# A change to a kernel

A Trainium2 kernel in Tile for eight cores. Each change is traced through the code before it is run; then its result is given, and at the end why.

## The inputs

From the reference program:

~~~python
D_MODEL = 1024
BATCH = 1
SEQ = 1024
DEPTH = 1
DEC_BATCH = 1
DEC_SEQ = 4096
PAST_LEN = 128
HEAD_DIM = 64
N_HEADS = 8
KV_HEADS = 2
GROUP = N_HEADS // KV_HEADS
D_ATTN = N_HEADS * HEAD_DIM
D_KV = KV_HEADS * HEAD_DIM
D_CONV = D_MODEL // 2
CONV_GROUPS = 8
D_MIX = D_ATTN + D_CONV
WINDOW = 128
BLOCK = 128
KEY_SPAN = BLOCK + 2 * WINDOW
CONV_K = 31
CONV_PAD = (CONV_K - 1) // 2
PROJ_WIDTH = D_ATTN + 2 * D_KV + D_ATTN + 2 * D_CONV + D_CONV
SPLITS = (D_ATTN, D_ATTN + D_KV, D_ATTN + 2 * D_KV, 2 * D_ATTN + 2 * D_KV,
          2 * D_ATTN + 2 * D_KV + 2 * D_CONV)
EPS = 1e-6
NEG = -1e30
kernel_name = "hymba_swa_conformer_encoder"
_drawn_inputs = setup_float32
def setup_float32(seed: int = 0) -> dict:
    key = jax.random.key(0)
    ks = jax.random.split(key, 12)
    f32 = jnp.float32
    x_prompt = jax.random.normal(ks[0], (BATCH, SEQ, D_MODEL), f32)
    x_sample = jax.random.normal(ks[1], (DEC_BATCH, DEC_SEQ, D_MODEL), f32)
    norm_g = 1.0 + 0.02 * jax.random.normal(ks[2], (DEPTH, D_MODEL), f32)
    w_in = jax.random.normal(ks[3], (DEPTH, D_MODEL, PROJ_WIDTH), f32) * D_MODEL ** -0.5
    attn_sink = 0.5 * jax.random.normal(ks[4], (DEPTH, N_HEADS), f32)
    dw_w = jax.random.normal(ks[5], (DEPTH, CONV_K, D_CONV), f32) * CONV_K ** -0.5
    dw_b = 0.02 * jax.random.normal(ks[6], (DEPTH, D_CONV), f32)
    conv_ln_g = 1.0 + 0.02 * jax.random.normal(ks[7], (DEPTH, D_CONV), f32)
    conv_ln_b = 0.02 * jax.random.normal(ks[8], (DEPTH, D_CONV), f32)
    w_out = jax.random.normal(ks[9], (DEPTH, D_MIX, D_MODEL), f32) * D_MIX ** -0.5
    final_g = 1.0 + 0.02 * jax.random.normal(ks[10], (D_MODEL,), f32)
    return {"x_prompt": x_prompt, "x_sample": x_sample, "norm_g": norm_g, "w_in": w_in,
            "attn_sink": attn_sink, "dw_w": dw_w, "dw_b": dw_b, "conv_ln_g": conv_ln_g,
            "conv_ln_b": conv_ln_b, "w_out": w_out, "final_g": final_g}
def setup_float32(seed=0):
    import zlib
    import numpy as np
    out = dict(_drawn_inputs(seed))
    spreads = {}
    factors = {'norm_g': 6.787,
     'attn_sink': 8.0,
     'dw_b': 18.662,
     'conv_ln_g': 34.932,
     'conv_ln_b': 35.617,
     'final_g': 8.497}
    for name, (base, spread) in spreads.items():
        noise = np.random.default_rng([zlib.crc32(name.encode()), seed]).standard_normal(out[name].shape)
        drawn = base * np.exp(spread * noise) if base else spread * noise
        out[name] = __import__('jax').numpy.asarray(drawn.astype(out[name].dtype))
    for name, factor in factors.items():
        out[name] = (out[name] * factor).astype(out[name].dtype)
    return out
def setup_inputs():
    return {k: jnp.asarray(v).astype(jnp.bfloat16) for k, v in setup_float32(0).items()}
~~~

## The kernel

This version passes the check below.

~~~python
import numpy as np
from concourse import bass, mybir
from concourse.libnrt import PhysicalAddress
from concourse.replica_groups import get_dma_mask_from_physical, logical_to_physical_core_id
BF = mybir.dt.bfloat16
F32 = mybir.dt.float32
ACT = mybir.ActivationFunctionType
ALU = mybir.AluOpType
D = 1024
NB = 5
T = NB * 128
EPS = 1e-6
SEG = (0, 544)
PADT = 704
GROUPS = [list(range(8))]
def input_shard_spec():
    ax = ("core_a", "core_b", "hbm")
    return {"x_prompt": (None, ax, None), "x_sample": (None, ax, None)}
def _tables():
    q = np.arange(128)[:, None]
    j = np.arange(384)[None, :]
    dist = np.abs(q - j + 128)
    far = np.where(dist <= 128, dist, 1e33).astype(np.float32)
    stack = (np.arange(128)[:, None] % 32 == np.arange(32)[None, :]).astype(np.float32)
    ident = np.eye(128, dtype=np.float32)
    edge = np.zeros((8, 2), np.float32)
    edge[0, 0] = 1e33
    edge[7, 1] = 1e33
    return ident, far, stack, edge
def kernel(tc, ins, outs):
    nc = tc.nc
    V, G, A, PE, SP = nc.vector, nc.gpsimd, nc.scalar, nc.tensor, nc.sync
    ident_np, far_np, stack_np, edge_np = _tables()
    ident_d = nc.inline_tensor(ident_np, "k_ident")
    far_d = nc.inline_tensor(far_np, "k_far")
    stack_d = nc.inline_tensor(stack_np, "k_stack")
    edge_d = nc.inline_tensor(edge_np, "k_edge")
    w_in = ins["w_in"][0]
    w_out_d = ins["w_out"][0]
    pid = nc.partition_id()
    from contextlib import ExitStack
    with ExitStack() as top:
        a = top.enter_context(tc.sbuf_pool(name="a", bufs=1))
        ov = top.enter_context(tc.sbuf_pool(name="ov", bufs=1))
        wk = top.enter_context(tc.sbuf_pool(name="wk", bufs=2))
        psum = top.enter_context(tc.psum_pool(name="ps", bufs=2))
        top.enter_context(tc.manual_schedule(engines={nc.gpsimd.engine}))
        x = a.tile([128, NB, D], BF, name="x")
        mixT = a.tile([128, 8, T], BF, name="mixT")
        w_out = a.tile([128, 8, D], BF, name="w_out")
        fg = a.tile([128, D], BF, name="fg")
        ident = a.tile([128, 128], BF, name="ident")
        mhalf = a.tile([128, 8], F32, name="mhalf")
        gate = a.tile([128, 8, T], BF, name="gate")
        qT = a.tile([128, 4, T], BF, name="qT")
        kv = a.tile([128, 2, 9, 128], BF, name="kv")
        h2 = a.tile([128, 4, PADT], BF, name="h2")
        def over(shape, dt, name, offset):
            return ov.tile(shape, dt, name=name, offset=offset)
        hT = over([128, 8, T], BF, "hT", 75264)
        identf = over([128, 128], F32, "identf", 74752)
        kvr = over([128, 10, 768], BF, "kvr", 54272)
        her = over([128, 10, 256], BF, "her", 16384)
        dw = over([32, 512], BF, "dw", 72704)
        V.memset(dw[:], 0.0)
        A.dma_start(out=identf[:], in_=ident_d[:, :])
        ng = a.tile([128, 8], BF, name="ng")
        G.dma_start(out=ng[:], in_=ins["norm_g"][0].rearrange("(k p) -> p k", p=128))
        for tb in range(4):
            SP.dma_start(out=x[:, tb, :], in_=ins["x_sample"][0, tb * 128:(tb + 1) * 128, :])
        SP.dma_start(out=x[:, 4, :], in_=ins["x_prompt"][0])
        w = {}
        offs = {"kv": (512, 256, 16384), "u": (1280, 1024, 0), "ga": (768, 512, 37888), "q": (0, 512, 21504),
                "gc": (2304, 512, 46080)}
        for name, (c0, n, off) in offs.items():
            w[name] = over([128, 8, n], BF, "w_" + name, off)
        pieces = [("q", 0, 512, 4), ("u", 512, 512, 2), ("u", 0, 512, 2), ("ga", 0, 512, 4),
                  ("gc", 0, 512, 8)]
        SP.dma_start(out=w["kv"][:], in_=w_in[:, 512:768].rearrange("(k p) n -> p k n", p=128))
        SP.dma_start(out=dw[0:31, :], in_=ins["dw_w"][0])
        prm = a.tile([128, 3, 4], BF, name="prm")
        for i, nm in enumerate(("dw_b", "conv_ln_g", "conv_ln_b")):
            SP.dma_start(out=prm[:, i, :], in_=ins[nm][0].rearrange("(b p) -> p b", p=128))
        sinkb = a.tile([128, 8], BF, name="sinkb")
        SP.dma_start(out=sinkb[:], in_=ins["attn_sink"][0:1, :].broadcast_to([128, 8]))
        stackf = a.tile([128, 32], F32, name="stackf")
        SP.dma_start(out=stackf[:], in_=stack_d[:, :])
        far = over([128, 384], F32, "far", 69632)
        SP.dma_start(out=far[:], in_=far_d[:, :])
        for name, h, m, kk in pieces:
            c0 = offs[name][0]
            for k in range(0, 8, kk):
                SP.dma_start(out=w[name][:, k:k + kk, h:h + m],
                             in_=w_in[k * 128:(k + kk) * 128, c0 + h:c0 + h + m].rearrange("(k p) n -> p k n", p=128))
        SP.dma_start(out=w_out[:], in_=w_out_d.rearrange("(k p) n -> p k n", p=128))
        V.memset(mhalf[:], -0.5)
        for s in (0, 9):
            V.memset(kvr[:, s, :], 0.0)
        V.memset(h2[:, :, 542:544], 0.0)
        V.memset(h2[:, :, 702:704], 0.0)
        he = a.tile([128, 4, 4, 16], BF, name="he")
        V.memset(he[:], 0.0)
        onesm = a.tile([128, 128], BF, name="onesm")
        V.memset(onesm[:], 1.0 / 512)
        ones1 = a.tile([128, 128], BF, name="ones1")
        V.memset(ones1[:], 1.0)
        V.tensor_copy(ident[:], identf[:])
        ngf = a.tile([128, 8], F32, name="ngf")
        V.tensor_copy(ngf[:], ng[:])
        ss = a.tile([128, NB], F32, name="ss")
        rr = a.tile([128, NB], F32, name="rr")
        kp = psum.tile([128, 512], F32, name="kp", tag="s", bufs=3)
        vp = psum.tile([128, 512], F32, name="vp", tag="s", bufs=3)
        kvp = psum.tile([128, 2, 128], F32, name="kvp", tag="s", bufs=3)
        xn, tp = {}, {}
        def square(tb):
            junk = wk.tile([128, D], BF, name="junk", tag="t1")
            A.activation(junk[:], x[:, tb, :], ACT.Square, scale=1.0 / 32, accum_out=ss[:, tb:tb + 1])
            G.tensor_scalar(ss[:, tb:tb + 1], ss[:, tb:tb + 1], EPS, 0.0, ALU.add, ALU.add)
            G.tensor_tensor(rr[:, tb:tb + 1], ss[:, tb:tb + 1], mhalf[:, 0:1], ALU.pow)
        def normed(tb):
            xn[tb] = wk.tile([128, D], BF, name="xn", tag="t2")
            V.tensor_scalar(xn[tb][:], x[:, tb, :], rr[:, tb:tb + 1], None, ALU.mult)
            tp[tb] = psum.tile([128, 8, 128], BF, name="tp", tag="t")
            for k in range(8):
                PE.transpose(tp[tb][:, k, :], xn[tb][:, k * 128:(k + 1) * 128], ident[:])
        def moved(tb):
            tok = slice(tb * 128, (tb + 1) * 128)
            V.tensor_tensor(hT[:, :, tok], tp[tb][:], ngf[:].unsqueeze(2).broadcast_to([128, 8, 128]), ALU.mult)
        def keys(tb):
            tok = slice(tb * 128, (tb + 1) * 128)
            ko = kp[:, tok] if tb < 4 else kvp[:, 0, :]
            vo = vp[:, tok] if tb < 4 else kvp[:, 1, :]
            for k in range(8):
                PE.matmul(ko, w["kv"][:, k, 0:128], hT[:, k, tok], start=k == 0, stop=k == 7)
            for k in range(8):
                PE.matmul(vo, hT[:, k, tok], w["kv"][:, k, 128:256], start=k == 0, stop=k == 7)
        with tc.manual_schedule(engines={nc.vector.engine, nc.tensor.engine}):
            for tb in range(NB):
                square(tb)
            normed(0)
            normed(1)
            for tb in range(NB):
                moved(tb)
                if tb + 2 < NB:
                    normed(tb + 2)
                keys(tb)
        A.copy(kv[:, 0, 1:5, :].rearrange("p b t -> p (b t)"), kp[:])
        A.copy(kv[:, 1, 1:5, :].rearrange("p b t -> p (b t)"), vp[:])
        A.copy(kv[:, :, 7, :], kvp[:])
        kve = a.tile([128, 2, 3, 128], BF, name="kve")
        edge = a.tile([128, 2], F32, name="edge")
        G.dma_start(out=edge[:], in_=edge_d[bass.ds(pid, 1), :].broadcast_to([128, 2]))
        G.dma_start(out=fg[:], in_=ins["final_g"][None, :].broadcast_to([128, D]))
        for e, s in enumerate((7, 4, 1)):
            V.tensor_copy(kve[:, :, e, :], kv[:, :, s, :])
        with tc.collective(replica_groups=GROUPS, shared_outs=[kvr[:]], sems=1) as cc:
            inc = cc.remote_dma_broadcast_einops(kvr[:, 1:9, :], kve[:].rearrange("p a b c -> p (a b c)"),
                                                 remote_sem=cc.sems[0], repeat="R p f -> S p R f")
            cc.wait_inc(cc.sems[0], inc, acquire=[kvr[:]])
        wq2 = over([128, 8, 4, 2, 64], BF, "wq2", 29696)
        for g in range(2):
            V.tensor_copy(wq2[:, :, :, g, :], w["q"][:, :, g * 256:(g + 1) * 256].rearrange("p k (i n) -> p k i n", i=4))
        prmf = a.tile([128, 3, 4], F32, name="prmf")
        hprm = a.tile([128, 3, 4], F32, name="hprm")
        sink = a.tile([128, 8], F32, name="sink")
        nsink = a.tile([128, 8], F32, name="nsink")
        stack = a.tile([128, 32], BF, name="stack")
        wst = a.tile([128, 16, 8], BF, name="wst")
        wc = a.tile([128, 128, 32], BF, name="wc")
        bias = [over([128, 8, 384], BF, "bias0", 85504), over([128, 8, 384], BF, "bias1", 91648),
                a.tile([128, 8, 384], BF, name="bias2"), a.tile([128, 8, 384], BF, name="bias3")]
        def build_bias(v):
            fv = far
            if v:
                fv = over([128, 384], F32, "farv%d" % v, 71168)
                G.tensor_copy(fv[:], far[:])
                if v & 1:
                    G.tensor_scalar(fv[:, 0:128], far[:, 0:128], edge[:, 0:1], 0.0, ALU.add, ALU.add)
                if v & 2:
                    G.tensor_scalar(fv[:, 256:384], far[:, 256:384], edge[:, 1:2], 0.0, ALU.add, ALU.add)
            for h in range(8):
                G.tensor_scalar(bias[v][:, h, :], fv[:], -(2.0 ** -(h + 1)), 0.0, ALU.mult, ALU.add)
        def params():
            V.tensor_copy(prmf[:], prm[:])
            V.tensor_scalar(hprm[:], prm[:], 0.5, None, ALU.mult)
            V.tensor_copy(sink[:], sinkb[:])
            V.tensor_scalar(nsink[:], sinkb[:], -1.0, None, ALU.mult)
            V.tensor_copy(stack[:], stackf[:])
            dwT = over([32, 16, 32], BF, "dwT", 73728)
            V.transpose(dwT[:].rearrange("p a b -> p (a b)"), dw[:])
            for j in range(4):
                V.tensor_scalar(wst[32 * j:32 * j + 32, :, :], dwT[:, :, j::4], 0.5, None, ALU.mult)
            G.tensor_tensor(wc[:], stack[:].unsqueeze(1).broadcast_to([128, 128, 32]),
                            wst[:].rearrange("p a k -> p (a k)").unsqueeze(2).broadcast_to([128, 128, 32]), ALU.mult)
            build_bias(0)
            build_bias(1)
        def banks(tags):
            while True:
                yield from tags
        def proj(wt, c0, big, small, wait=None):
            for k in range(8):
                lhsT = wt[:, k, c0:c0 + 128]
                PE.matmul(big, lhsT, hT[:, k, 0:512], start=k == 0, stop=k == 7)
                PE.matmul(small, lhsT, hT[:, k, 512:640], start=k == 0, stop=k == 7)
                yield
        BUFS = {"m": 2, "p": 1, "s": 3, "t": 2}
        def bank(tag):
            return psum.tile([128, 512], F32, name="bk_" + tag, tag=tag, bufs=BUFS[tag])
        def gates(nm, tags):
            pp = bank("p")
            o = 0 if nm == "ga" else 4
            for i in range(4):
                pb = bank(next(tags))
                yield from proj(w[nm], i * 128, pb[:], pp[:, i * 128:(i + 1) * 128])
                tg = wk.tile([128, 512], BF, name="tg")
                A.activation(tg[:], pb[:], ACT.Tanh, scale=0.5)
                V.scalar_tensor_tensor(gate[:, o + i, 0:512], tg[:], 1.0, pb[:], ALU.add, ALU.mult)
            tg = wk.tile([128, 512], BF, name="tg")
            A.activation(tg[:], pp[:], ACT.Tanh, scale=0.5)
            V.scalar_tensor_tensor(gate[:, o:o + 4, 512:640], tg[:].rearrange("p (i t) -> p i t", i=4), 1.0,
                                   pp[:].rearrange("p (i t) -> p i t", i=4), ALU.add, ALU.mult)
        def drain(gen):
            for _ in gen:
                pass
        tags = banks(("m", "t", "s"))
        params()
        qp = bank("p")
        for i in range(4):
            qb = bank(next(tags))
            drain(proj(wq2[:].rearrange("p k i g n -> p k (i g n)"), i * 128, qb[:], qp[:, i * 128:(i + 1) * 128]))
            A.mul(qT[:, i, 0:512], qb[:], 0.125)
        A.mul(qT[:, :, 512:640], qp[:].rearrange("p (i t) -> p i t", i=4), 0.125)
        bias_of = (bias[1], bias[0], bias[0], bias[2], bias[3])
        def attention(tb, fill, gated=True):
            bt = bias_of[tb]
            s0 = tb if tb < 4 else 6
            tok = slice(tb * 128, (tb + 1) * 128)
            nm_ = wk.tile([128, 8], F32, name="nm_")
            sm = wk.tile([128, 8], F32, name="sm")
            av = wk.tile([128, 8, 64], F32, name="av", bufs=1)
            def scores(i):
                ps = []
                for g in range(2):
                    sp_ = psum.tile([128, 384], F32, name="sp_", tag="s", bufs=3)
                    PE.matmul(sp_[:], qT[64 * g:64 * g + 64, i, tok],
                              kv[64 * g:64 * g + 64, 0, s0:s0 + 3, :].rearrange("p a t -> p (a t)"),
                              start=True, stop=True)
                    ps.append(sp_)
                out = []
                for g in range(2):
                    h = 4 * g + i
                    V.tensor_tensor_reduce(ps[g][:], ps[g][:], bt[:, h, :], -1.0, nsink[:, h:h + 1],
                                           ALU.add, ALU.min, nm_[:, h:h + 1])
                    p = wk.tile([128, 384], BF, name="p", bufs=4)
                    A.activation(p[:], ps[g][:], ACT.Exp, bias=nm_[:, h:h + 1], scale=-1.0, accum_out=sm[:, h:h + 1])
                    out.append(p)
                return out
            nxt = scores(0)
            yield fill
            for i in range(4):
                cur = nxt
                if i < 3:
                    nxt = scores(i + 1)
                yield fill
                ptv = psum.tile([128, 512], F32, name="ptv", tag="t", bufs=2)
                pt = ptv[:].bitcast(BF)
                for g in range(2):
                    for kb in range(3):
                        c = (g * 3 + kb) * 128
                        PE.transpose(pt[:, c:c + 128], cur[g][:, kb * 128:(kb + 1) * 128], ident[:])
                pts = wk.tile([128, 2, 3, 128], BF, name="pts")
                (V.tensor_copy if i % 2 else A.copy)(pts[:].rearrange("p g k t -> p (g k t)"), pt[:, 0:768])
                yield fill
                for g in range(2):
                    for kb in range(3):
                        PE.matmul(ptv[:, 384 + 64 * g:448 + 64 * g], pts[:, g, kb, :],
                                  kv[:, 1, s0 + kb, 64 * g:64 * g + 64], start=kb == 0, stop=kb == 2)
                A.copy(av[:, i::4, :], ptv[:, 384:512].rearrange("p (g d) -> p g d", g=2))
            es = wk.tile([128, 8], F32, name="es")
            V.tensor_tensor(es[:], nm_[:], sink[:], ALU.add)
            A.activation(es[:], es[:], ACT.Exp)
            den = wk.tile([128, 8], F32, name="den")
            V.tensor_tensor(den[:], es[:], sm[:], ALU.add)
            V.tensor_scalar(den[:], den[:], 0.5, None, ALU.mult)
            rd = wk.tile([128, 8], F32, name="rd")
            V.reciprocal(rd[:], den[:])
            ao = wk.tile([128, 8, 64], BF, name="ao")
            (V if tb in (0, 4) else G).tensor_tensor(ao[:], av[:], rd[:].unsqueeze(2).broadcast_to([128, 8, 64]), ALU.mult)
            yield 2 * fill
            aoT = psum.tile([128, 4, 128], BF, name="aoT", tag="t", bufs=2)
            for i in range(4):
                PE.transpose(aoT[:, i, :], ao[:].rearrange("p h d -> p (h d)")[:, i * 128:(i + 1) * 128], ident[:])
            if gated:
                V.tensor_tensor(mixT[:, 0:4, tok], aoT[:], gate[:, 0:4, tok], ALU.mult)
            else:
                V.tensor_copy(mixT[:, 0:4, tok], aoT[:])
        hc = over([128, 4, T], BF, "hc", 69632)
        def conv():
            pp = bank("p")
            for b in range(4):
                pb = bank("m")
                for k in range(8):
                    for q in range(4):
                        PE.matmul(pb[32 * q:32 * q + 32, :], wc[:, (4 * b + q) * 8 + k, :],
                                  st[:, b, q, 4 * k:4 * k + 512], start=k == 0, stop=k == 7, tile_position=(0, 32 * q))
                    for q in range(4):
                        PE.matmul(pp[32 * q:32 * q + 32, b * 128:(b + 1) * 128], wc[:, (4 * b + q) * 8 + k, :],
                                  st[:, b, q, 544 + 4 * k:544 + 4 * k + 128], start=k == 0, stop=k == 7,
                                  tile_position=(0, 32 * q))
                    if k % 2:
                        yield
                A.activation(hc[:, b, 0:512], pb[:], ACT.Identity, bias=prmf[:, 0, b:b + 1])
                A.activation(hc[:, b, 512:640], pp[:, b * 128:(b + 1) * 128], ACT.Identity, bias=prmf[:, 0, b:b + 1])
        rbs = a.tile([128, T], BF, name="rbs")
        def conv_norm():
            mb, mp = bank("m"), bank("t")
            for b in range(4):
                PE.matmul(mb[:], onesm[:], hc[:, b, 0:512], start=b == 0, stop=b == 3)
                PE.matmul(mp[:, 0:128], onesm[:], hc[:, b, 512:640], start=b == 0, stop=b == 3)
            yield
            V.tensor_tensor(hc[:, :, 512:640], hc[:, :, 512:640], mp[:, 0:128].unsqueeze(1).broadcast_to([128, 4, 128]),
                            ALU.subtract)
            sq = over([128, 4, T], BF, "sq", 33792)
            for b in range(4):
                V.tensor_tensor(hc[:, b, 0:512], hc[:, b, 0:512], mb[:], ALU.subtract)
                (A.activation(sq[:, b, :], hc[:, b, :], ACT.Square) if b % 2 == 0 else
                 G.tensor_tensor(sq[:, b, :], hc[:, b, :], hc[:, b, :], ALU.mult))
                for _ in range(4):
                    yield
            var = bank("t")
            for tb in range(NB):
                for b in range(4):
                    PE.matmul(var[:, tb:tb + 1], sq[:, b, tb * 128:(tb + 1) * 128], onesm[:, 0:1],
                              start=b == 0, stop=b == 3)
            ve = a.tile([128, NB], F32, name="ve")
            V.tensor_scalar(ve[:], var[:, 0:NB], EPS, None, ALU.add)
            rs = a.tile([128, NB], F32, name="rs")
            G.tensor_tensor(rs[:], ve[:], mhalf[:, 0:NB], ALU.pow)
            for _ in range(6):
                yield
            rb, rp = bank("m"), bank("t")
            for tb in range(NB):
                dg = wk.tile([128, 128], BF, name="dg")
                V.tensor_scalar(dg[:], ident[:], rs[:, tb:tb + 1], None, ALU.mult)
                PE.matmul(rb[:, tb * 128:(tb + 1) * 128] if tb < 4 else rp[:, 0:128], ones1[:], dg[:], start=True, stop=True)
            A.copy(rbs[:, 0:512], rb[:])
            A.copy(rbs[:, 512:640], rp[:, 0:128])
        def conv_out():
            for b in range(4):
                z0 = wk.tile([128, T], BF, name="z0", tag="t1")
                V.tensor_tensor(z0[:], hc[:, b, :], rbs[:], ALU.mult)
                tz = wk.tile([128, T], BF, name="tz", tag="t2")
                A.activation(tz[:], z0[:], ACT.Tanh, scale=hprm[:, 1, b:b + 1], bias=hprm[:, 2, b:b + 1])
                V.tensor_scalar(z0[:], z0[:], prmf[:, 1, b:b + 1], prmf[:, 2, b:b + 1], ALU.mult, ALU.add)
                V.tensor_tensor(z0[:], z0[:], gate[:, 4 + b, :], ALU.mult)
                V.scalar_tensor_tensor(mixT[:, 4 + b, :], tz[:], 1.0, z0[:], ALU.add, ALU.mult)
        ev = {1: (0, "e1"), 2: (16384, "e2"), 0: (32768, "e0"), 3: (49152, "e3"), 4: (65536, "e4")}
        cnt = [0]
        P2P = (1, 2, 0, 3, 4)
        last = ExitStack()
        slots = {}
        def open_last():
            for tb in P2P:
                slots[tb] = over([128, 8, D], BF, ev[tb][1], ev[tb][0])
            slots["cc"] = last.enter_context(tc.collective(replica_groups=GROUPS,
                                                           shared_outs=[slots[tb][:] for tb in P2P], sems=len(P2P)))
        def send(tb, o):
            if tb not in P2P:
                every = over([128, 8, D], BF, ev[tb][1], ev[tb][0])
                with tc.collective(replica_groups=GROUPS, shared_outs=[every[:]], sems=1) as cc:
                    inc = cc.remote_dma_broadcast_einops(every[:], o[:], remote_sem=cc.sems[0],
                                                         repeat="R p f -> S p R f")
                    cc.wait_inc(cc.sems[0], inc, acquire=[every[:]])
                return every
            every, cc = slots[tb], slots["cc"]
            sem = cc.sems[P2P.index(tb)]
            for arm in tc.SwitchCoreId([mybir.EngineType.Pool], n=128):
                rank = arm.logical % 8
                root = arm.logical - rank
                dst = [logical_to_physical_core_id(root + r, arm.node_id_4) for r in range(8)]
                to = PhysicalAddress.from_phys(dst[0], node_id=arm.node_id_4)
                masks = [get_dma_mask_from_physical(d, dst[0]) for d in dst]
                cc.remote_dma(every[:, rank, :], o[:], remote_sem=sem, pid=to.pnc, routing_id=to.rid,
                              dma_engine_mask=masks[rank])
                if rank == 0:
                    cc.wait_inc(sem, sum(m.bit_count() for m in masks), acquire=[every[:]])
            return every
        def output(tb):
            n_ = cnt[0] % 2
            cnt[0] += 1
            y = over([128, D], F32, "y%d" % tb, 85504 + 4096 * n_)
            o = over([128, D], BF, "o%d" % tb, 93696 + 2048 * n_)
            s2 = wk.tile([128, 4], F32, name="s2")
            for n in range(2):
                ps = bank("m")
                for k in range(8):
                    PE.matmul(ps[:], mixT[:, k, tb * 128:(tb + 1) * 128], w_out[:, k, n * 512:(n + 1) * 512],
                              start=k == 0, stop=k == 7)
                    yield
                half = slice(n * 512, (n + 1) * 512)
                V.scalar_tensor_tensor(y[:, half], ps[:], 0.25, x[:, tb, half], ALU.mult, ALU.add)
                junk = wk.tile([128, 512], BF, name="junk2")
                A.activation(junk[:], y[:, half], ACT.Square, scale=1.0 / 32, accum_out=s2[:, n:n + 1])
            V.tensor_scalar(s2[:, 2:3], s2[:, 0:1], s2[:, 1:2], EPS, ALU.add, ALU.add)
            G.tensor_tensor(s2[:, 3:4], s2[:, 2:3], mhalf[:, 0:1], ALU.pow)
            V.scalar_tensor_tensor(o[:], y[:], s2[:, 3:4], fg[:], ALU.mult, ALU.mult)
            every = send(tb, o)
            if tb < 4:
                dst = outs[1][0].rearrange("(r b p) f -> b p r f", r=8, b=4)[tb]
            else:
                dst = outs[0][0].rearrange("(r p) f -> p r f", r=8)
            SP.dma_start(out=dst, in_=every[:], cond=pid == 0)
        def mix(main, filler):
            for n in main:
                for _ in range(n):
                    next(filler, None)
        def both(g1, g2):
            live = [g1, g2]
            while live:
                for g in list(live):
                    if next(g, live) is live:
                        live.remove(g)
                    else:
                        yield 1
        def seq(*gens):
            for g in gens:
                for _ in g:
                    yield 1
        for s in (0, 9):
            V.memset(her[:, s, :], 0.0)
        def conv_in():
            for b in range(4):
                if b % 2 == 0:
                    pp = bank("p")
                    pv = pp[:].rearrange("p (b e t) -> p b e t", b=2, e=2)
                gb, vb = bank("m"), bank("m")
                yield from proj(w["u"], 512 + b * 128, gb[:], pv[:, b % 2, 0, :])
                tg = wk.tile([128, 512], BF, name="tg")
                A.activation(tg[:], gb[:], ACT.Tanh, scale=0.5)
                yield from proj(w["u"], b * 128, vb[:], pv[:, b % 2, 1, :])
                V.scalar_tensor_tensor(h2[:, b, 15:527], tg[:], 1.0, vb[:], ALU.add, ALU.mult)
                if b % 2:
                    tg = wk.tile([128, 512], BF, name="tg")
                    tp_ = tg[:, 0:256].rearrange("p (b t) -> p b t", b=2)
                    A.activation(tp_, pv[:, :, 0, :], ACT.Tanh, scale=0.5)
                    V.scalar_tensor_tensor(h2[:, b - 1:b + 1, 559:687], tp_, 1.0, pv[:, :, 1, :], ALU.add, ALU.mult)
            for e, o in enumerate((559, 15, 687 - 15, 527 - 15)):
                V.tensor_copy(he[:, :, e, 0:15], h2[:, :, o:o + 15])
        coll = ExitStack()
        cc = coll.enter_context(tc.collective(replica_groups=GROUPS, shared_outs=[her[:]], sems=1))
        f = conv_in()
        mix(attention(1, 3, False), f)
        mix(attention(2, 3, False), f)
        drain(f)
        inc = cc.remote_dma_broadcast_einops(her[:, 1:9, :], he[:].rearrange("p a b c -> p (a b c)"),
                                             remote_sem=cc.sems[0], repeat="R p f -> S p R f")
        cc.wait_inc(cc.sems[0], inc, acquire=[her[:]])
        coll.close()
        kvr6 = kvr[:].rearrange("p s (a e t) -> p s a e t", a=2, e=3)
        G.tensor_copy(kv[:, :, 0, :], kvr6[:, bass.ds(pid, 1), :, 1, :].squeeze(1))
        G.tensor_copy(kv[:, :, 6, :], kvr6[:, bass.ds(pid, 1), :, 0, :].squeeze(1))
        G.tensor_copy(kv[:, :, 5, :], kvr6[:, bass.ds(pid + 2, 1), :, 2, :].squeeze(1))
        G.tensor_copy(kv[:, :, 8, :], kvr6[:, bass.ds(pid + 2, 1), :, 0, :].squeeze(1))
        build_bias(2)
        build_bias(3)
        her6 = her[:].rearrange("p s (b e t) -> p s b e t", b=4, e=4)
        G.tensor_copy(h2[:, :, 544:559], her6[:, bass.ds(pid, 1), :, 2, 0:15].squeeze(1))
        G.tensor_copy(h2[:, :, 0:15], her6[:, bass.ds(pid, 1), :, 3, 0:15].squeeze(1))
        G.tensor_copy(h2[:, :, 687:702], her6[:, bass.ds(pid + 2, 1), :, 0, 0:15].squeeze(1))
        G.tensor_copy(h2[:, :, 527:542], her6[:, bass.ds(pid + 2, 1), :, 1, 0:15].squeeze(1))
        st = over([128, 4, 4, PADT], BF, "st", 0)
        for q in range(4):
            for j in range(4):
                (SP if j % 2 else G).dma_start(out=st[32 * j:32 * j + 32, :, q, 0:PADT - 3],
                              in_=h2[32 * q:32 * q + 32, :, j:j + PADT - 3])
        f = gates("ga", banks(("m",)))
        mix(attention(0, 3, False), f)
        drain(f)
        for tb in (1, 2, 0):
            tok = slice(tb * 128, (tb + 1) * 128)
            G.tensor_tensor(mixT[:, 0:4, tok], mixT[:, 0:4, tok], gate[:, 0:4, tok], ALU.mult)
        drain(conv())
        f = both(conv_norm(), gates("gc", banks(("m",))))
        mix(attention(3, 4), f)
        drain(f)
        conv_out()
        open_last()
        drain(output(1))
        f = output(2)
        mix(attention(4, 1), f)
        drain(f)
        for tb in (0, 3, 4):
            drain(output(tb))
        last.close()
~~~

## The check

Each version is built for the chip and then run in the instruction-level simulator with its race detector on. The run must end, and the outputs must be finite and agree with the reference within bounds. A version can fail by a data race, a semaphore race, a deadlock, NaN or inf, wrong values, a read of memory that it has not written, or a refusal by the build. The simulator fills memory that was never written with NaN and refuses most reads of bytes that still belong to an earlier tile. Tile gives a tile its slot at its first write; tiles of one tag take their slots in the order in which the code first writes them, while other ready work may be reordered; a deadlock over slots is found when the kernel is built.

## Change 1, to the kernel above

~~~diff
--- before.py
+++ after.py
@@ -54,9 +54,9 @@
         gate = a.tile([128, 8, T], BF, name="gate")
         qT = a.tile([128, 4, T], BF, name="qT")
         kv = a.tile([128, 2, 9, 128], BF, name="kv")
-        h2 = a.tile([128, 4, PADT], BF, name="h2")
         def over(shape, dt, name, offset):
             return ov.tile(shape, dt, name=name, offset=offset)
+        h2 = over([128, 4, PADT], BF, "h2", 97792)
         hT = over([128, 8, T], BF, "hT", 75264)
         identf = over([128, 128], F32, "identf", 74752)
         kvr = over([128, 10, 768], BF, "kvr", 54272)
@@ -135,7 +135,9 @@
                 PE.matmul(ko, w["kv"][:, k, 0:128], hT[:, k, tok], start=k == 0, stop=k == 7)
             for k in range(8):
                 PE.matmul(vo, hT[:, k, tok], w["kv"][:, k, 128:256], start=k == 0, stop=k == 7)
-        with tc.manual_schedule(engines={nc.vector.engine, nc.tensor.engine}):
+        dve_order = ExitStack()
+        dve_order.enter_context(tc.manual_schedule(engines={nc.vector.engine}))
+        with tc.manual_schedule(engines={nc.tensor.engine}):
             for tb in range(NB):
                 square(tb)
             normed(0)
@@ -149,18 +151,18 @@
         A.copy(kv[:, 1, 1:5, :].rearrange("p b t -> p (b t)"), vp[:])
         A.copy(kv[:, :, 7, :], kvp[:])
         kve = a.tile([128, 2, 3, 128], BF, name="kve")
+        for e, s in enumerate((7, 4, 1)):
+            V.tensor_copy(kve[:, :, e, :], kv[:, :, s, :])
+        wq2 = over([128, 8, 4, 2, 64], BF, "wq2", 29696)
+        for g in range(2):
+            V.tensor_copy(wq2[:, :, :, g, :], w["q"][:, :, g * 256:(g + 1) * 256].rearrange("p k (i n) -> p k i n", i=4))
         edge = a.tile([128, 2], F32, name="edge")
         G.dma_start(out=edge[:], in_=edge_d[bass.ds(pid, 1), :].broadcast_to([128, 2]))
         G.dma_start(out=fg[:], in_=ins["final_g"][None, :].broadcast_to([128, D]))
-        for e, s in enumerate((7, 4, 1)):
-            V.tensor_copy(kve[:, :, e, :], kv[:, :, s, :])
         with tc.collective(replica_groups=GROUPS, shared_outs=[kvr[:]], sems=1) as cc:
             inc = cc.remote_dma_broadcast_einops(kvr[:, 1:9, :], kve[:].rearrange("p a b c -> p (a b c)"),
                                                  remote_sem=cc.sems[0], repeat="R p f -> S p R f")
             cc.wait_inc(cc.sems[0], inc, acquire=[kvr[:]])
-        wq2 = over([128, 8, 4, 2, 64], BF, "wq2", 29696)
-        for g in range(2):
-            V.tensor_copy(wq2[:, :, :, g, :], w["q"][:, :, g * 256:(g + 1) * 256].rearrange("p k (i n) -> p k i n", i=4))
         prmf = a.tile([128, 3, 4], F32, name="prmf")
         hprm = a.tile([128, 3, 4], F32, name="hprm")
         sink = a.tile([128, 8], F32, name="sink")
@@ -191,10 +193,9 @@
             V.transpose(dwT[:].rearrange("p a b -> p (a b)"), dw[:])
             for j in range(4):
                 V.tensor_scalar(wst[32 * j:32 * j + 32, :, :], dwT[:, :, j::4], 0.5, None, ALU.mult)
+        def build_wc():
             G.tensor_tensor(wc[:], stack[:].unsqueeze(1).broadcast_to([128, 128, 32]),
                             wst[:].rearrange("p a k -> p (a k)").unsqueeze(2).broadcast_to([128, 128, 32]), ALU.mult)
-            build_bias(0)
-            build_bias(1)
         def banks(tags):
             while True:
                 yield from tags
@@ -225,6 +226,9 @@
                 pass
         tags = banks(("m", "t", "s"))
         params()
+        dve_order.close()
+        for v in range(3):
+            build_bias(v)
         qp = bank("p")
         for i in range(4):
             qb = bank(next(tags))
@@ -295,7 +299,7 @@
                 V.tensor_tensor(mixT[:, 0:4, tok], aoT[:], gate[:, 0:4, tok], ALU.mult)
             else:
                 V.tensor_copy(mixT[:, 0:4, tok], aoT[:])
-        hc = over([128, 4, T], BF, "hc", 69632)
+        hc = over([128, 4, T], BF, "hc", 97792)
         def conv():
             pp = bank("p")
             for b in range(4):
@@ -308,8 +312,7 @@
                         PE.matmul(pp[32 * q:32 * q + 32, b * 128:(b + 1) * 128], wc[:, (4 * b + q) * 8 + k, :],
                                   st[:, b, q, 544 + 4 * k:544 + 4 * k + 128], start=k == 0, stop=k == 7,
                                   tile_position=(0, 32 * q))
-                    if k % 2:
-                        yield
+                    yield
                 A.activation(hc[:, b, 0:512], pb[:], ACT.Identity, bias=prmf[:, 0, b:b + 1])
                 A.activation(hc[:, b, 512:640], pp[:, b * 128:(b + 1) * 128], ACT.Identity, bias=prmf[:, 0, b:b + 1])
         rbs = a.tile([128, T], BF, name="rbs")
@@ -346,15 +349,16 @@
                 PE.matmul(rb[:, tb * 128:(tb + 1) * 128] if tb < 4 else rp[:, 0:128], ones1[:], dg[:], start=True, stop=True)
             A.copy(rbs[:, 0:512], rb[:])
             A.copy(rbs[:, 512:640], rp[:, 0:128])
-        def conv_out():
+        def conv_out(t0, t1):
+            n = t1 - t0
             for b in range(4):
                 z0 = wk.tile([128, T], BF, name="z0", tag="t1")
-                V.tensor_tensor(z0[:], hc[:, b, :], rbs[:], ALU.mult)
+                V.tensor_tensor(z0[:, 0:n], hc[:, b, t0:t1], rbs[:, t0:t1], ALU.mult)
                 tz = wk.tile([128, T], BF, name="tz", tag="t2")
-                A.activation(tz[:], z0[:], ACT.Tanh, scale=hprm[:, 1, b:b + 1], bias=hprm[:, 2, b:b + 1])
-                V.tensor_scalar(z0[:], z0[:], prmf[:, 1, b:b + 1], prmf[:, 2, b:b + 1], ALU.mult, ALU.add)
-                V.tensor_tensor(z0[:], z0[:], gate[:, 4 + b, :], ALU.mult)
-                V.scalar_tensor_tensor(mixT[:, 4 + b, :], tz[:], 1.0, z0[:], ALU.add, ALU.mult)
+                A.activation(tz[:, 0:n], z0[:, 0:n], ACT.Tanh, scale=hprm[:, 1, b:b + 1], bias=hprm[:, 2, b:b + 1])
+                V.tensor_scalar(z0[:, 0:n], z0[:, 0:n], prmf[:, 1, b:b + 1], prmf[:, 2, b:b + 1], ALU.mult, ALU.add)
+                (G if b % 2 else V).tensor_tensor(z0[:, 0:n], z0[:, 0:n], gate[:, 4 + b, t0:t1], ALU.mult)
+                V.scalar_tensor_tensor(mixT[:, 4 + b, t0:t1], tz[:, 0:n], 1.0, z0[:, 0:n], ALU.add, ALU.mult)
         ev = {1: (0, "e1"), 2: (16384, "e2"), 0: (32768, "e0"), 3: (49152, "e3"), 4: (65536, "e4")}
         cnt = [0]
         P2P = (1, 2, 0, 3, 4)
@@ -364,28 +368,28 @@
             for tb in P2P:
                 slots[tb] = over([128, 8, D], BF, ev[tb][1], ev[tb][0])
             slots["cc"] = last.enter_context(tc.collective(replica_groups=GROUPS,
-                                                           shared_outs=[slots[tb][:] for tb in P2P], sems=len(P2P)))
+                                                           shared_outs=[slots[tb][:] for tb in P2P], sems=len(P2P) + 1))
         def send(tb, o):
-            if tb not in P2P:
-                every = over([128, 8, D], BF, ev[tb][1], ev[tb][0])
-                with tc.collective(replica_groups=GROUPS, shared_outs=[every[:]], sems=1) as cc:
-                    inc = cc.remote_dma_broadcast_einops(every[:], o[:], remote_sem=cc.sems[0],
-                                                         repeat="R p f -> S p R f")
-                    cc.wait_inc(cc.sems[0], inc, acquire=[every[:]])
-                return every
             every, cc = slots[tb], slots["cc"]
-            sem = cc.sems[P2P.index(tb)]
             for arm in tc.SwitchCoreId([mybir.EngineType.Pool], n=128):
                 rank = arm.logical % 8
                 root = arm.logical - rank
                 dst = [logical_to_physical_core_id(root + r, arm.node_id_4) for r in range(8)]
                 to = PhysicalAddress.from_phys(dst[0], node_id=arm.node_id_4)
                 masks = [get_dma_mask_from_physical(d, dst[0]) for d in dst]
-                cc.remote_dma(every[:, rank, :], o[:], remote_sem=sem, pid=to.pnc, routing_id=to.rid,
-                              dma_engine_mask=masks[rank])
                 if rank == 0:
-                    cc.wait_inc(sem, sum(m.bit_count() for m in masks), acquire=[every[:]])
+                    cc.wait_entry_barrier(synchronizes=[every[:]])
+                for sem, rows in parts(tb):
+                    if rank:
+                        cc.remote_dma(every[rows, rank, :], o[rows, :], remote_sem=cc.sems[sem], pid=to.pnc,
+                                      routing_id=to.rid, dma_engine_mask=masks[rank])
+                    else:
+                        cc.wait_inc(cc.sems[sem], sum(m.bit_count() for m in masks[1:]), acquire=[every[rows]])
             return every
+        def parts(tb):
+            if tb == P2P[-1]:
+                return [(len(P2P) - 1, slice(0, 64)), (len(P2P), slice(64, 128))]
+            return [(P2P.index(tb), slice(0, 128))]
         def output(tb):
             n_ = cnt[0] % 2
             cnt[0] += 1
@@ -410,7 +414,9 @@
                 dst = outs[1][0].rearrange("(r b p) f -> b p r f", r=8, b=4)[tb]
             else:
                 dst = outs[0][0].rearrange("(r p) f -> p r f", r=8)
-            SP.dma_start(out=dst, in_=every[:], cond=pid == 0)
+            SP.dma_start(out=dst[:, 0, :], in_=o[:], cond=pid == 0)
+            for _, rows in parts(tb):
+                SP.dma_start(out=dst[rows, 1:8, :], in_=every[rows, 1:8, :], cond=pid == 0)
         def mix(main, filler):
             for n in main:
                 for _ in range(n):
@@ -451,7 +457,9 @@
         cc = coll.enter_context(tc.collective(replica_groups=GROUPS, shared_outs=[her[:]], sems=1))
         f = conv_in()
         mix(attention(1, 3, False), f)
+        build_wc()
         mix(attention(2, 3, False), f)
+        build_bias(3)
         drain(f)
         inc = cc.remote_dma_broadcast_einops(her[:, 1:9, :], he[:].rearrange("p a b c -> p (a b c)"),
                                              remote_sem=cc.sems[0], repeat="R p f -> S p R f")
@@ -462,8 +470,6 @@
         G.tensor_copy(kv[:, :, 6, :], kvr6[:, bass.ds(pid, 1), :, 0, :].squeeze(1))
         G.tensor_copy(kv[:, :, 5, :], kvr6[:, bass.ds(pid + 2, 1), :, 2, :].squeeze(1))
         G.tensor_copy(kv[:, :, 8, :], kvr6[:, bass.ds(pid + 2, 1), :, 0, :].squeeze(1))
-        build_bias(2)
-        build_bias(3)
         her6 = her[:].rearrange("p s (b e t) -> p s b e t", b=4, e=4)
         G.tensor_copy(h2[:, :, 544:559], her6[:, bass.ds(pid, 1), :, 2, 0:15].squeeze(1))
         G.tensor_copy(h2[:, :, 0:15], her6[:, bass.ds(pid, 1), :, 3, 0:15].squeeze(1))
@@ -480,13 +486,15 @@
         for tb in (1, 2, 0):
             tok = slice(tb * 128, (tb + 1) * 128)
             G.tensor_tensor(mixT[:, 0:4, tok], mixT[:, 0:4, tok], gate[:, 0:4, tok], ALU.mult)
-        drain(conv())
-        f = both(conv_norm(), gates("gc", banks(("m",))))
-        mix(attention(3, 4), f)
+        f = conv()
+        mix(attention(3, 3), f)
         drain(f)
-        conv_out()
+        drain(both(conv_norm(), gates("gc", banks(("m",)))))
+        conv_out(128, 384)
         open_last()
         drain(output(1))
+        conv_out(384, 640)
+        conv_out(0, 128)
         f = output(2)
         mix(attention(4, 1), f)
         drain(f)
~~~

### Trace

Step 1. The hunks in order.
- `h2` moves from pool `a` to `ov` at 97792.
- Vector manual order now runs from the norm section to the end of `params()`; the tensor manual section keeps its extent.
- The `kve` and `wq2` copies move ahead of the edge and `fg` DMAs and the first collective.
- The `wc` product becomes `build_wc()`. `build_bias` 0 to 2 follow `params()`, and `build_bias(3)` follows attention(2).
- `hc` moves from 69632 to 97792.
- `conv()` yields at every k and is interleaved with attention(3).
- `conv_out(t0, t1)` works on ranges, with two multiplies on Pool.
- The last collective has six semaphores. Rank 0 no longer sends; block 4 is sent in two halves.
- The output store is split: `o` supplies slot r=0, `every[rows, 1:8]` supplies the rest.

Step 2. Space and overlap of `h2`. Its size is 4·704·2 = 5632 bytes, so it occupies 97792 to 103424. The old top of `ov` was 93696 + 2048·2 = 97792, which is also the end of bias1 (91648 + 6144). So `ov` grows by 5632 and `a` shrinks by 5632, a net change of zero. `over` is now defined before its use. The only other tile above 97792 is `hc`, 5120 bytes, ending at 102912.

Step 3. Can `hc` take the bytes while `h2` is needed? The `h2` readers are the `he` copies and the eight DMAs into `st`. `hc` is first written by `A.activation(hc[:, b, 0:512], pb[:], ...)`, whose `pb` comes from matmuls on `st`. The `over` call for `hc` stands before the `h2` writes of `conv_in`, but a slot is given at first write, and that comes after all `h2` accesses in code order. No later line reads `h2`. Not a fault.

Step 4. Vector order. The strict sequence is: memsets already traced, then moved and normed, `kve`, `wq2`, `prmf` through `wst`. `kve` needs the three `A.copy` results, which need `kp`, `vp` and `kvp`, complete after keys(4). Keys need `moved(4)`, earlier in the Vector order. `wq2` needs only the `q` DMA. Does any of these need a Pool instruction issued later? `normed` needs `rr`, made by Pool first of all; nothing in `params()` now needs Pool. The Pool collective needs `kve`, and no Vector entry in the section needs `kvr` back. There is no cycle. The contexts close in nested order: tensor inside, then `dve_order`.

Step 5. Pool order from the squares on: squares, edge, `fg`, collective one, bias 0, 1, 2, the opening of collective two, ao(1), `wc`, ao(2), bias 3, collective two's broadcast. `far` (69632 to 71168) and `farv` (71168 to 72704) meet `dw` only at 72704. `farv1`, `farv2`, `farv3` share bytes, all written and read on Pool in turn as successive tiles, so Tile orders them. With `hc` gone from 69632, the next tile over `far` is e4, written after attention(2) is long past. `edge` is loaded before bias 1. attention(1) reads bias[0], attention(0) bias[1], attention(3) bias[2], attention(4) bias[3]; each is built earlier in the code. `wc` needs `stack` and `wst` from `params()`, and is first read in `conv()`. Each has a writer before its reader.

Step 6. PSUM with `conv` inside attention(3). `conv` takes one "p" and the two "m" banks; attention takes "s" (3) and "t" (2). The tags are disjoint. Attention(3, 3) asks for 3 at nine yields and 6 at one, 33 in all; `conv` gives 8·4 = 32. The drain finishes whatever remains. In `pp`, each b is a closed group on its own columns before b+1 starts; a start of the next b clears bits but not data, as the Trainium skill's PSUM page states, so finished columns survive. Attention's row-tile pairs have their own `sp_` banks.

Step 7. `both(conv_norm(), gates("gc"))`. The "m" order is mb, pb0, then pb1 near the ninth turn, while mb is read until the fourth subtraction. Does pb1 wait on something behind it? pb0 is freed by its tanh and Vector multiply, neither of which needs pb1; mb's subtractions need only mb and `hc`. "p" for `gates` waits for conv's `pp`, read by Scalar copies already traced. "t" goes mp, var, rp with no attention competing. `sq` at 33792 to 38912 covers `wq2` and part of `w_ga`, whose readers are drained. No slot cycle appears.

Step 8. `conv_out`. For (128, 384), n = 256: `z0[:, 0:n]` is written before each read and `tz` likewise; no columns beyond n are read. The ranges 128–384, 384–640 and 0–128 cover 640 columns once. output(1) reads tokens 128–256 and output(2) 256–384, both ready; outputs 0, 3, 4 follow the other two calls. After `open_last()` the shared slots span 0 to 81920, while the later `conv_out` calls read `hc` at 97792, `rbs` and `gate`, all outside. Had `hc` stayed at 69632, e4 would have covered it. The Pool multiply has SBUF operands only, so the bar on PSUM operands for GpSimd does not touch it. Its Vector consumer is a dependency that Tile sees.

Step 9. The last readers of `hT` and `w_gc` are `gates("gc")`, of `sq` the `var` matmuls, both drained earlier. Every reader precedes the opening in the code.

Step 10. Sends. Blocks 1, 2, 0, 3 use semaphores 0 to 3; block 4 uses 4 and 5; `sems=len(P2P) + 1` is 6. Rank 0 waits for `masks[1:]`, matching seven senders, rank 0's own increment being removed with its DMA. Each half of block 4 has its own semaphore and the same seven masks, so no wait can be met by the other half's increments. The DMA page warns about in-flight transfers sharing a semaphore; none is shared. `parts` is defined after `send` but before any call.

Step 11. Does rank 0 still hold back peers? Formerly its own `remote_dma` was in line; now `cc.wait_entry_barrier(synchronizes=[every[:]])` precedes `wait_inc`. Peers wait in their own `remote_dma` path. The call is made five times on one collective; whether a repeat is accepted is not shown in the printed code. A Pool wait for block 1 on core 0 comes before the Pool multiplies of the later `conv_out`, but peers' block 1 does not depend on those, so no circular wait is visible.

Step 12. Unwritten bytes: `every[:, 0, :]` is never written now. Is it read? The store reads `every[rows, 1:8, :]` only, and slot 0 comes from `o[:]`, which is core 0's rank 0 data in the same bf16. `acquire=[every[rows]]` covers both halves for block 4. `o` is reused two outputs later, behind the store's read by Tile's dependency. The output rows are all covered: r=0 once, r=1..7 once.

Step 13. Weighing. No overlap, count or order fails in the printed lines. The riskiest new access is the store of `every[rows, 1:8, :]`, closed by `cc.wait_inc(cc.sems[sem], sum(m.bit_count() for m in masks[1:]), acquire=[every[rows]])`. The remaining doubt lies in the repeated entry-barrier call. The forecast is a pass.

Verdict before the run: it passes the check (chance of passing: 73 in 100).

### Result

The version passed the check.

## Why change 1 passed

A near version deadlocked:

~~~text
concourse.bass_interp.DeadlockException: Deadlock detected!
Tile e4_1733 (needed by I-1734, InstRemoteDMABroadcastHostgenTriggerAnt from kernel.py::370) is waiting for a slot of tag 'offset=65536 bytes=16384 bufs=1 align_bytes=32' of pool 'ov' (bufs=1); live tiles on the bytes of that tag's free slots: hc_499.
Tile bk_m_2449 (needed by I-2450, InstMatmult from kernel.py::402) is waiting for a slot of tag 'm' of pool 'ps' (bufs=2); all of that tag's slots are held by bk_m_2272, bk_m_2284.
Tile z0_1941 (needed by I-1942, InstTensorTensor from kernel.py::356) is waiting for a slot of tag 't1' of pool 'wk' (bufs=2); all of that tag's slots are held by z0_1920, z0_1934.
[cut]
~~~

From that version to this one:

~~~diff
--- before.py
+++ after.py
@@ -55,7 +55,7 @@
         qT = a.tile([128, 4, T], BF, name="qT")
         kv = a.tile([128, 2, 9, 128], BF, name="kv")
-        h2 = a.tile([128, 4, PADT], BF, name="h2")
         def over(shape, dt, name, offset):
             return ov.tile(shape, dt, name=name, offset=offset)
+        h2 = over([128, 4, PADT], BF, "h2", 97792)
         hT = over([128, 8, T], BF, "hT", 75264)
         identf = over([128, 128], F32, "identf", 74752)
@@ -300,5 +300,5 @@
             else:
                 V.tensor_copy(mixT[:, 0:4, tok], aoT[:])
-        hc = over([128, 4, T], BF, "hc", 69632)
+        hc = over([128, 4, T], BF, "hc", 97792)
         def conv():
             pp = bank("p")
~~~

The weakest place is `open_last()`, which now stands between `conv_out(128, 384)` and the two later `conv_out` calls that still read `hc`. It opens e4 at 65536 to 81920. With `hc` at 97792 (to 102912) the two share no bytes. The line that keeps this right is `hc = over([128, 4, T], BF, "hc", 97792)`. Moving `h2` into `ov` at the same offset gives `hc` that space, because every `h2` access precedes the first `hc` write.

The near version differs only in those two places. Its `hc` lay at 69632 to 74752, inside e4, and the message names it: e4_1733 waits on bytes where `hc_499` is live.

The likely rest of the cycle: Pool keeps code order, so I-1734 precedes the Pool multiplies of the calls after it. `z0_1920` and `z0_1934` look like b = 1 and b = 3 of one call, held for those multiplies. `z0_1941` then waits, so the last `hc` reads never come.

The rule comes from the statement of Tile and the message: a slot is given at first write, once live tiles have left its bytes. In the earlier kernel `hc` at 69632 was safe because the whole `conv_out()` preceded `open_last()`.

On a chip. No chip run of this version is shown, and a pass in the simulator leaves that open.

The trace in hindsight. Step 8 decided it: "Had `hc` stayed at 69632, e4 would have covered it."

- Step 3, "the eight DMAs into `st`": four q times four j gives 16.
- Step 4, "made by Pool first of all": `G.dma_start(out=ng[:]` is issued on Pool earlier.
- Step 7, "covers `wq2`": `sq` covers only 33792 to 37888 of it, 4096 of 8192 bytes.
- Step 10, "none is shared": the seven senders of a block (or of a half of block 4) all raise one semaphore; this is safe because rank 0 waits for the sum over `masks[1:]`.
- Step 11, "a Pool wait for block 1 on core 0 comes before": `wait_inc` by default executes nothing and holds no engine; later accesses to the acquired buffer wait.

Step 11's "Peers wait in their own `remote_dma` path" is a guess. Its doubt about five entry-barrier calls is settled in the simulator by the pass.

To carry over. When a tile's last reads are moved past the opening of shared buffers at fixed offsets, compare their byte ranges, and check whether those reads depend on work queued behind the opening on an engine that keeps code order.
